# A change to a kernel

A Trainium2 kernel in raw Bass. Each change is traced through the code before it is run; then its result is given, and at the end why.

## The inputs

From the reference program:

~~~python
D_MODEL = 1024
BATCH = 1
SEQ = 512
DEPTH = 2
HEAD_DIM = 64
D_MIX = D_MODEL
DN_HEADS = 6
DN_WIDTH = DN_HEADS * HEAD_DIM
FX_HEADS = 6
FX_WIDTH = FX_HEADS * HEAD_DIM
POOL_GROUPS = 4
POOL_WIDTH = D_MIX - DN_WIDTH - FX_WIDTH
POOL_GROUP_DIM = POOL_WIDTH // POOL_GROUPS
POOL_WINDOWS = (2, 4, 8, 16)
CONV_WIDTH = 4
DN_CHUNK = 64
FX_BLOCK = 128
D_FF = 2816
N_EXPERTS = 8
TOP_K = 2
D_FF_EXPERT = 1536
N_DENSE = (DEPTH + 1) // 2
N_MOE = DEPTH // 2
EPS = 1e-6
N_IN = 4 * DN_WIDTH + 2 * DN_HEADS + 3 * FX_WIDTH + FX_HEADS + POOL_WIDTH
F32 = jnp.float32
DEPTH_2 = 1
CHUNK = 64
N_MEM = 256
A_HEADS = 8
A_HEAD_DIM = 64
A_WIDTH = A_HEADS * A_HEAD_DIM
DECAY_LORA = 64
AAA_LORA = 64
GATE_LORA = 128
LNX_EPS = 64e-5
B_BLOCKS = 8
B_WIDTH = 512
B_BLOCK_DIM = B_WIDTH // B_BLOCKS
B_CONV = 4
LRU_C = 8.0
X_HEADS = 4
X_HEAD_DIM = D_MODEL // X_HEADS
FFN_CONV = 3
NORM_EPS = 1e-6
RWKV_COLS = 3 * A_WIDTH + DECAY_LORA + AAA_LORA + GATE_LORA
_drawn_inputs = setup_inputs
def setup_inputs(seed=0):
    out = dict(first_inputs(seed))
    for name, value in second_inputs(seed + 1).items():
        if name != "x":
            out[name + "_2"] = value
    return out
def setup_inputs(seed=0):
    import zlib
    import numpy as np
    out = dict(_drawn_inputs(seed))
    spreads = {}
    factors = {'fx_qnorm': 3.849,
     'fx_knorm': 3.444,
     'b_in_2': 2.725,
     'k_k_2': 8.0,
     'k_a_2': 3.254,
     'lnx_g_2': 4.09,
     'lnx_b_2': 8.0,
     'conv_b_b_2': 3.892,
     'b_rg_a_2': 8.0,
     'b_rg_x_2': 8.0,
     'norm_x_g_2': 8.0,
     'norm_mem_g_2': 7.849,
     'ffn_conv_b_2': 33.618,
     'norm_ffn_g_2': 8.0}
    for name, (base, spread) in spreads.items():
        noise = np.random.default_rng([zlib.crc32(name.encode()), seed]).standard_normal(out[name].shape)
        drawn = base * np.exp(spread * noise) if base else spread * noise
        out[name] = __import__('jax').numpy.asarray(drawn.astype(out[name].dtype))
    for name, factor in factors.items():
        out[name] = (out[name] * factor).astype(out[name].dtype)
    return out
~~~

## The kernel

This version passes the check below. Parts that the changes do not touch are left out, as marked.

~~~python
import math
from contextlib import ExitStack
import concourse.bass as bass
from concourse import mybir
F32 = mybir.dt.float32
F32R = mybir.dt.float32r
ALU = mybir.AluOpType
ACT = mybir.ActivationFunctionType
AX = mybir.AxisListType
P = 128
T = 512
D = 1024
DT = D // P
TT = T // P
HD = 64
CH = 64
NCH = T // CH
EPS = 1e-6
BANK = 512
SLOT = 3 * DT * P
EARLY, EARLY_AT = DT // 2 * 3 * P, 223_200
class Machine:
    def __init__(self, nc, ins, out):
        self.nc, self.ins, self.out = nc, ins, out
        self.columns = {}
        self.phases = 0
        self.all_banks = None
        self.free_sems, self.cleared_sems = [], []
    def name(self, what):
        self.phases += 1
        return f"{what}_{self.phases}"
# ... lines 32 to 37 stand in the diff
        self.m, self.nc, self.what, self.sems, self.tensors = m, m.nc, m.name(what), [], 0
    def sb(self, name, shape, dt=F32):
        self.tensors += 1
        return self.enter_context(self.nc.sbuf_tensor(f"{self.what}_{self.tensors}_{name}", shape, dt))
    def banks(self):
        return self.m.all_banks
    def sem(self, name):
        s = self.m.free_sems.pop() if self.m.free_sems else self.nc.alloc_semaphore(f"{name}_{self.what}_{len(self.sems)}")
        self.sems.append(s)
        return s
    def __exit__(self, *error):
        result = super().__exit__(*error)
        if error[0] is None and self.sems:
            for s in self.sems:
                self.nc.gpsimd.sem_clear(s)
            self.m.free_sems += self.m.cleared_sems
            self.m.cleared_sems = self.sems
        return result
class Part:
    def __init__(self, sync=None, gpsimd=None, tensor=None, scalar=None, vector=None, start=None, first_tap=None, taps=None,
                 squares=None, sums=None, root=None, scaled=None, steps=None, opened=None):
        self.sync, self.gpsimd, self.tensor, self.scalar, self.vector = sync, gpsimd, tensor, scalar, vector
        self.start, self.first_tap, self.taps, self.squares, self.sums = start, first_tap, taps, squares, sums
        self.root, self.scaled, self.steps, self.opened = root, scaled, steps, opened
def k_major(w):
    return w.rearrange("(k p) n -> p k n", p=P)
def row_params(m):
    rows, i = [], m.ins
    def vectors(names, ap, n, width=P, twice=False):
        src = ap.rearrange("(k p) -> k p", p=width)
        rows.append((names, src, n // width, width, twice))
    layers = lambda name: [f"{name}_{l}" for l in range(2)]
    flat = lambda ap: ap.rearrange("a n -> (a n)")
    vectors(layers("norm1"), flat(i["norm1"]), D)
    vectors(layers("norm2"), flat(i["norm2"]), D)
    vectors([f"dn_conv_{l}_{j}" for l in range(2) for j in range(4)], i["dn_conv"].rearrange("l j n -> (l j n)"), 9 * P)
    vectors(layers("dn_onorm"), flat(i["dn_onorm"]), HD, HD, True)
    vectors(layers("fx_qnorm"), flat(i["fx_qnorm"]), HD, HD, True)
    vectors(layers("fx_knorm"), flat(i["fx_knorm"]), HD, HD, True)
    vectors(layers("pool_scale"), flat(i["pool_scale"]), 2 * P)
    vectors(layers("a_log"), flat(i["dn_a_log"]), 6, 6)
    vectors(layers("dt_bias"), flat(i["dn_dt_bias"]), 6, 6)
    vectors(layers("f_bias"), flat(i["fx_f_bias"]), 6, 6)
    for name, n in (("norm_mix_g", D), ("norm_x_g", D), ("norm_mem_g", D), ("norm_ffn_g", D), ("b_in", 4864),
                    ("mu_shift", 1792), ("w0", 512), ("a0", 512), ("k_k", 512), ("k_a", 512), ("lnx_g", 512),
                    ("lnx_b", 512), ("conv_b_b", 512), ("b_rg_a", 512), ("b_rg_x", 512), ("lru_lambda", 512),
                    ("ffn_conv_b", 2816)):
        vectors([name], i[name + "_2"][0], n)
    vectors(["norm_final_g"], i["norm_final_g_2"], D)
    vectors(["r_k"], i["r_k_2"][0].rearrange("h d -> (h d)"), 512)
    vectors([f"conv_b_w_{j}" for j in range(4)], flat(i["conv_b_w_2"][0]), 512)
    vectors([f"ffn_conv_w_{j}" for j in range(3)], flat(i["ffn_conv_w_2"][0]), 2816)
    return rows
def setup_phase(m, persist):
    nc = m.nc
    params = row_params(m)
    total = sum(len(names) * n for names, _, n, _, _ in params)
    stages = -(-total // P)
    m.early = Early(m, EARLY_AT)
    m.ident = persist.sb("ident", [P, P])
    m.ones = persist.sb("ones", [P, P])
    m.pair_ones = persist.sb("pair_ones", [P, P])
    m.params = persist.sb("params", [P, stages * P])
    m.xT = persist.sb("xT", [P, DT, T])
    m.eps = persist.sb("eps", [P, 1])
    m.eye = persist.sb("eye", [P, CH])
    m.hi_at = -(-nc.sbuf_base // 32) * 32
    m.act_hi = persist.sb("act_hi", [P, DT, T], F32R)
    m.lo_at = -(-nc.sbuf_base // 32) * 32
    m.act_lo = persist.sb("act_lo", [P, DT, T], F32R)
    mask_buffers(m, persist)
    with Phase(m, "setup") as ph:
        stage = ph.sb("stage", [P, stages, P])
        xs, rows = ph.sb("xs", [P, TT, D]), ph.sb("rows", [P, 3 * P])
        ps = ph.banks()
        zeroed, filled, const, masked = ph.sem("zeroed"), ph.sem("filled"), ph.sem("const"), ph.sem("masked")
        x_landed = [ph.sem(f"x_landed{t}") for t in range(TT)]
        turned, copied_even, copied_odd = ph.sem("turned"), ph.sem("copied_even"), ph.sem("copied_odd")
        block = ph.enter_context(nc.Block())
        places, at = [], 0
# ... lines 118 to 128 left out
        def _(pool):
            pool.memset(stage[:, :, :], 0.0).then_inc(zeroed, 1)
            pool.memset(m.ident[:, :], 0.0).then_inc(const, 1)
# ... lines 132 to 138 left out
            pool.affine_select(out=m.ident[:, :], in_=m.ident[:, :], compare_op=ALU.not_equal, fill=1.0, base=0,
# ... lines 140 to 151 left out
        def _(pe):
            pe.wait_ge(const, 7)
            for t in range(TT):
                pe.wait_ge(x_landed[t], 16)
                for k in range(DT):
                    last = pe.transpose(ps[:, k, t * P:(t + 1) * P], xs[:, t, k * P:(k + 1) * P], m.ident[:, :])
# ... lines 158 to 160 left out
            for s in range(stages):
                pe.wait_ge(copied_odd if s % 2 else copied_even, s // 2 + 1)
                pe.transpose(ps[:, s, 0:P], stage[:, s, :], m.ident[:, :]).then_inc(turned, 1)
# ... lines 164 to 182 left out
    def __init__(self, m, ph, ps, x, gain, hi, lo, n=T, full=None, rstd=None, keep=None):
# ... lines 184 to 255 left out
        self.tiles, self.hi, self.lo = tiles, hi, lo
# ... lines 257 to 325 left out
        kt, width, at = sources[0].shape[1], sum(src.shape[2] for src in sources), 0
# ... lines 327 to 336 left out
        self.after, self.tiles_a_group = after, tiles_a_group
# ... lines 338 to 347 left out
        tiles = self.half(q)
# ... lines 349 to 370 left out
def dense_phase(m, make_jobs, what="dense", first=None, then=None, slot_size=SLOT):
    nc = m.nc
    with Phase(m, what) as ph:
# ... lines 374 to 376 left out
        ps = ph.banks()
# ... lines 378 to 392 left out
        at = [[0, 0], [0, 0]]
# ... lines 394 to 450 left out
        def walk(eng, split_group, empty, before, then, at_first, after_second, extra, opened=None):
# ... lines 452 to 558 left out
        def _(pe):
# ... lines 560 to 603 left out
            if first:
                turn_identity(m, pe, ps[:, bank(0, 0), 0:P], 8)
            for j, job in enumerate(jobs):
                def body(i, k, j=j, job=job):
# ... lines 608 to 629 left out
                    for tiles, f in [(tiles, f) for tiles in passes for f in range(job.nf)]:
# ... lines 631 to 655 left out
                        for t in tiles:
# ... lines 657 to 663 left out
                            cols = slice(at * P, (at + 1) * P)
                            begin, end = t == passes[0][0], t == passes[-1][-1]
                            pe.matmul(out, lo[:, t, cols], x_hi, start=begin, stop=False)
                            pe.matmul(out, hi[:, t, cols], x_lo, start=False, stop=False)
                            last = pe.matmul(out, hi[:, t, cols], x_hi, start=False, stop=end)
# ... lines 669 to 714 left out
    half = 11
# ... lines 716 to 725 left out
    m.before = persist.sb("before", [P, CH])
# ... lines 727 to 756 left out
        for half in halves:
# ... lines 758 to 760 left out
    for half in halves:
# ... lines 762 to 768 left out
        for half in halves:
# ... lines 770 to 776 left out
def chunk_phase(m, r):
# ... lines 778 to 780 left out
    with Phase(m, "chunk") as ph:
# ... lines 782 to 784 left out
        ps = ph.banks()
# ... lines 786 to 793 left out
        rows = lambda k: slice(k * HD, (k + 1) * HD)
        chunk = lambda t, half: slice(t * P + half * CH, t * P + (half + 1) * CH)
        cols = lambda p, k: slice(p * P + k * HD, p * P + (k + 1) * HD)
# ... lines 797 to 827 left out
        def _(pe):
# ... lines 829 to 840 left out
            def from_v(p):
# ... lines 842 to 845 left out
                for k, half, t in by_chunk:
                    last = pe.matmul(at(5, half, k, t), ak[rows(half), p, k, t, :], r.v_tok[rows(half), t, cols(p, k)],
                                     start=True, stop=True)
                last.then_inc(z_full, 1)
                for k, half, t in by_half:
                    last = pe.matmul(at_two(6, k, half, t), r.v_tok[rows(half), t, cols(p, k)], qk[rows(half), p, k, t, :],
# ... lines 852 to 892 left out
            with pe.Fori(0, L - 2) as i:
                for p in range(pairs):
# ... lines 895 to 897 left out
                    turn_identity(m, pe, ps[:, (p + 1) % 4, 0:P], 1)
# ... lines 899 to 907 left out
            for p in range(pairs):
# ... lines 909 to 911 left out
                for k, half, t in by_half:
                    last = pe.matmul(at_two(2 * (p % 2), k, half, t), r.a_tok[rows(half), t, cols(p, k)], xt[rows(half), p, k, t, :],
# ... lines 914 to 971 left out
def scan_and_read_phase(m, r, then):
# ... lines 973 to 977 left out
    with Phase(m, "scan") as ph:
        ps = ph.banks()
        u_full, u_new, s_full, s_dec, s_new, crossed, inside = (
            {x: ph.sem(f"{s}_{x}") for x in chains} for s in ("u_full", "u_new", "s_full", "s_dec", "s_new", "crossed", "inside"))
        held = ph.sb("held", [P, pairs, HD])
        block = ph.enter_context(nc.Block())
        rows = lambda k: slice(k * HD, (k + 1) * HD)
# ... lines 985 to 999 left out
        def _(pe):
# ... lines 1001 to 1006 left out
            def across(c, x):
# ... lines 1008 to 1011 left out
                last.then_inc(crossed[x], 1)
# ... lines 1013 to 1041 left out
            for c in range(1, NCH):
# ... lines 1043 to 1046 left out
                if c > 1:
                    pe.wait_ge(crossed["odd"], c - 1)
# ... lines 1049 to 1056 left out
                pe.wait_ge(crossed["even"], c)
# ... lines 1058 to 1061 left out
            pe.wait_ge(crossed["odd"], NCH - 1)
# ... lines 1063 to 1098 left out
def turn_part(m, ph, ps, pairs, n=T, banks=8):
    nt = n // P
    tiles = [(src, dst, tile) for src, dst, k in pairs for tile in range(k)]
    turned, kept = ph.sem("turned"), ph.sem("kept")
    def tensor(pe):
        for k, (src, _, tile) in enumerate(tiles):
            if k >= banks:
                pe.wait_ge(kept, k - banks + 1)
            for t in range(nt):
                last = pe.transpose(ps[:, k % banks, t * P:(t + 1) * P], src[:, tile, t * P:(t + 1) * P], m.ident[:, :])
# ... lines 1109 to 1134 left out
    return Job(groups, nf, load, hi if hi is not None else m.act_hi, lo if lo is not None else m.act_lo, dve, n=more.get("n", T))
def add_job(m, w, ps, nf=2):
# ... lines 1137 to 1149 left out
def woven_phase(m, what, make_groups, first, make_aside):
    nc = m.nc
    with Phase(m, what) as ph:
# ... lines 1153 to 1156 left out
        ps = ph.banks()
# ... lines 1158 to 1168 left out
        bank = lambda g: 4 * (g % 2)
# ... lines 1170 to 1238 left out
        def _(pe):
            turn_identity(m, pe, ps[:, bank(0), 0:P], 8)
# ... lines 1241 to 1298 left out
def dn_aside(m, ph, ps, taken, l, mix, s, r, fx):
# ... lines 1300 to 1308 left out
    row = [ph.sb(f"row{q}", [P, T]) for q in range(2)]
# ... lines 1310 to 1327 left out
    def gpsimd(pool):
# ... lines 1329 to 1350 left out
        for o in range(0, P, 32):
            pool.tensor_copy(r.row_of_head[o:o + 32, :], m.ident[o:o + 32, o:o + 6]).then_inc(rows_done, 1)
# ... lines 1353 to 1377 left out
    def keep(act, n, dst, p, bank=7):
# ... lines 1379 to 1518 left out
        for rows, total in ((slice(0, HD), into), (slice(HD, P), src)):
# ... lines 1520 to 1597 left out
    def turn(pe, src, p, bank=7):
        for t in range(TT):
            last = pe.transpose(ps[:, bank, t * P:(t + 1) * P], src[:, p, t * P:(t + 1) * P], m.ident[:, :])
# ... lines 1601 to 1668 left out
def forget_attention_part(m, ph, ps, r, fx, masked):
# ... lines 1670 to 1721 left out
    def turn_back(pe, n):
# ... lines 1723 to 1726 left out
        for i in range(j, TT):
            last = pe.transpose(ps[:, 6, i * P:(i + 1) * P], prob[:, TT * (h % 2) + i, j * P:(j + 1) * P], m.ident[:, :])
# ... lines 1729 to 1739 left out
    def tensor(pe, n):
        if n == -1:
            for p in range(3):
                if p >= 2:
                    pe.wait_ge(v_kept, p - 1)
                for t in range(TT):
                    last = pe.transpose(ps[:, 4 + p % 2, t * P:(t + 1) * P], v[:, p, t * P:(t + 1) * P], m.ident[:, :])
# ... lines 1747 to 1809 left out
def dn_core_phase(m, layer, r, fx, ready, then):
    nc = m.nc
    pairs, L = 3, 6
    with Phase(m, "core") as ph:
# ... lines 1814 to 1817 left out
        ps = ph.banks()
# ... lines 1819 to 1832 left out
        rows = lambda k: slice(k * HD, (k + 1) * HD)
        chunk = lambda t, half: slice(t * P + half * CH, t * P + (half + 1) * CH)
        cols = lambda p, k: slice(p * P + k * HD, p * P + (k + 1) * HD)
# ... lines 1836 to 1877 left out
        def _(pe):
# ... lines 1879 to 1905 left out
            turn_identity(m, pe, ps[:, 7, 0:P], 9)
# ... lines 1907 to 1975 left out
            for p in range(pairs):
# ... lines 1977 to 1979 left out
                for k, half, t in by_half:
                    last = pe.matmul(at_two(0, k, half, t), r.a_tok[rows(half), t, cols(p, k)], xt[rows(half), p, k, t, :],
# ... lines 1982 to 1986 left out
                for k, half, t in by_chunk:
                    last = pe.matmul(at(2 + p % 2, half, k, t), xt[rows(half), p, k, t, :], r.z_tok[rows(half), t, cols(p, k)],
# ... lines 1989 to 1991 left out
            for c in range(NCH):
# ... lines 1993 to 2008 left out
                for p in range(pairs):
                    for k in range(2):
                        last = pe.matmul(ps[rows(k), 2 + c % 2, p * HD:(p + 1) * HD], r.bd_tok[o:o + CH, t, cols(p, k)],
                                         r.u_tok[o:o + CH, t, cols(p, k)], start=p == 0, stop=p == pairs - 1, skip_group_check=True)
                last.then_inc(s_full, 1)
                attention.tensor(pe, SCAN + 2 * c + 1)
            def within(p):
# ... lines 2016 to 2018 left out
                for t in range(TT):
                    for k in range(2):
                        for half in range(2):
                            last = pe.matmul(at_two(b, k, half, t), r.u_tok[rows(half), t, cols(p, k)], r.qb[rows(half), p, k, t, :],
# ... lines 2023 to 2203 left out
def gate_sources(m, l, rows=slice(0, DT)):
# ... lines 2205 to 2303 left out
def route_phase(m, route, x_tok, x_rows, place, lists, table, slots, spare, piece):
# ... lines 2305 to 2307 left out
    with Phase(m, "route") as ph:
# ... lines 2309 to 2323 left out
        tiles, begin, end = (ph.sb(n, [P, 1]) for n in ("tiles", "begin", "end"))
        limits, more = (ph.sb(n, [P, LIMITS]) for n in ("limits", "more"))
        mine, shift, before = (ph.sb(n, [P, N]) for n in ("mine", "shift", "before"))
        RUN, PROB, NTH, ONE = (slice(32 * q, 32 * q + E) for q in range(4))
        DEEP = 3 * 32 + E
        ps = ph.banks()
# ... lines 2330 to 2393 left out
        def _(pe):
            def turn(n):
# ... lines 2396 to 2398 left out
                for k in range(4):
                    last = pe.transpose(ps[:, 2 + n % RING, k * P:(k + 1) * P], h[:, 4 * half + k, t * P:(t + 1) * P], m.ident[:, :])
# ... lines 2401 to 2411 left out
            for t in range(TT):
                of_tile = slice(t * QUAD, t * QUAD + E)
                last = pe.transpose(ps[:, 4 + t, 0:E], by_expert[of_tile, :], m.ident[of_tile, of_tile])
# ... lines 2415 to 2423 left out
            turn_identity(m, pe, ps[:, 1, 0:P], TURNS[0])
            pe.wait_ge(v_done, STEPS["prob"])
            for b, src in ((0, chosen), (7, chosen), (1, prob)):
                for t in range(TT):
                    last = pe.transpose(ps[0:E, b, t * P:(t + 1) * P], src[:, t, :], m.ident[:, :])
# ... lines 2429 to 2431 left out
            pe.wait_ge(v_done, STEPS["tiles"])
# ... lines 2433 to 2436 left out
            turn_identity(m, pe, ps[:, 5, 0:P], TURNS[1])
# ... lines 2438 to 2499 left out
            assert n == STEPS["tiles"]
# ... lines 2501 to 2523 left out
def experts_phase(m, x_rows, y_rows, place, lists, table, slots, spare, piece, then):
# ... lines 2525 to 2532 left out
        for half in group:
# ... lines 2534 to 2545 left out
    with Phase(m, "experts") as ph:
# ... lines 2547 to 2563 left out
        ps = ph.banks()
# ... lines 2565 to 2699 left out
        def _(dve):
# ... lines 2701 to 2726 left out
            picks(slice(0, 1))
            keep_list(0)
            rest_half(0, 0, 0)
            rest_half(0, 0, 1)
            rest_gathered(0)
            with dve.Fori(0, items(dve)) as i:
                for v in range(U):
                    if v in (2, 4, 6):
                        dve.wait_ge(silu_o_done, i * PAIRS + v // 2)
                        dve.wait_ge(raw_used, i * HALVES + (HALVES + 2 * v))
                        dve.tensor_tensor(h_o[:, :], h_o[:, :], ps[:, 5, 0:P], ALU.mult).then_inc(h_done, 1)
                    rest_half(i, v + 1, 0)
                    rest_half(i, v + 1, 1)
                    if v == 0:
                        dve.wait_ge(list_kept, i * 2 + 2)
                        dve.wait_ge(y_kept_second, i + 1)
                        dve.wait_ge(y_kept_first, i + 1)
                        dve.wait_ge(yo_kept, i * 2 + 2)
                        dve.tensor_copy(slot_weight[:, :], of_slot[:, :, 1]).then_inc(weighed, 1)
                        picks(bass.ds(i + 1, 1))
                    if v == 3:
                        dve.scalar_tensor_tensor(out=way_back[:, 0:2], in0=of_slot[:, :, 2], scalar=0.0, in1=spare[:, :],
                                                 op0=ALU.is_equal, op1=ALU.mult).then_inc(way_step, 1)
                        dve.wait_ge(way_step, i * 3 + 1)
                        dve.tensor_tensor(way_back[:, 0:2], way_back[:, 0:2], of_slot[:, :, 2], ALU.add).then_inc(way_step, 1)
                        dve.wait_ge(way_step, i * 3 + 2)
                        dve.scalar_tensor_tensor(out=way_back[:, 2:4], in0=way_back[:, 1:2].to_broadcast([P, 2]), scalar=float(DT),
                                                 in1=piece[:, :], op0=ALU.mult, op1=ALU.add).then_inc(way_step, 1)
                        dve.wait_ge(way_step, i * 3 + 3)
                        dve.wait_ge(y_free, i + 1)
                        dve.tensor_copy(way_of_slot[:, 1:3], way_back[:, 2:4])
                        dve.tensor_copy(way_of_slot[:, 0:1], way_back[:, 0:1]).then_inc(way_made, 1)
                        dve.wait_ge(weighed, i + 1)
                        dve.wait_ge(rows_landed, i * 32 + 32)
                        keep_list(i + 1)
                    if v < A and v % 2:
                        j = v // 2
                        dve.wait_ge(used, i * U + (v + 3))
                        dve.wait_ge(silu_done, i * PAIRS + (j + 2))
                        dve.tensor_tensor(h[:, :], h[:, :], ps[:, 1, :], ALU.mult)
                    if v in (2, 4, 6):
                        j = v // 2 - 1
                        dve.wait_ge(ht_rounded, i * PAIRS + (j + 1))
                        dve.tensor_tensor(ht_lo[:, 4 * j:4 * j + 4, :], four(2 + j % 2), ht_hi[:, 4 * j:4 * j + 4, :].bitcast(F32),
                                          ALU.subtract).then_inc(ht_done, 1)
                    if v == U - 2:
                        rest_gathered(i + 1)
                dve.wait_ge(used, i * U + (U + 2))
                dve.tensor_scalar(y[:, BANK:D], ps[:, 7, :], slot_weight[:, 0:1], None, ALU.mult).then_inc(y_kept_second, 1)
                dve.wait_ge(raw_used, i * HALVES + (HALVES + 2 * U))
                dve.tensor_scalar(y_o[:, 1, :], ps[:, 5, 0:P], slot_weight[:, 1:2], None, ALU.mult).then_inc(yo_kept, 1)
            for n in range(2 * TT):
                t = n % TT
                cols = slice(t * P, (t + 1) * P)
                if n >= TT:
                    dve.wait_ge(tile_added, n - TT + 1)
                dve.wait_ge(tile_turned, n + 1)
                dve.tensor_tensor(m.xT[:, :, cols], m.xT[:, :, cols], ps[:, 2 * t:2 * t + 2, :].rearrange("p b (d n) -> p (b d) n", n=P),
                                  ALU.add).then_inc(tile_added, 1)
        @block.tensor
        def _(pe):
            def list_slots(n):
                pe.wait_ge(picked, n * TT + TT)
                for t in range(TT):
                    pe.matmul(ps[:, 3, 0:3], pick[:, t, 0:P], lists[:, t, bass.ds(n, 1), :], start=t == 0, stop=t == TT - 1)
                for t in range(TT):
                    last = pe.matmul(ps[:, 3, 3:6], pick[:, t, P:PICKED], lists[:, t, bass.ds(n, 1), :], start=t == 0, stop=t == TT - 1)
                last.then_inc(listed, 1)
            def turn_rows(n):
                pe.wait_ge(rows_landed, n * 32 + 32)
                for b in range(2):
                    for d in range(4 * b, 4 * b + 4):
                        last = pe.transpose(ps[:, b, (d % 4) * P:(d % 4 + 1) * P], xg[:, d * P:(d + 1) * P], m.ident[:, :])
                    last.then_inc(xg_turned, 1)
                for d in range(DT):
                    last = pe.transpose(ps[:, 3, d * QUAD:(d + 1) * QUAD], xg_o[:, d * P:(d + 1) * P], m.ident[0:QUAD, 0:QUAD])
                last.then_inc(xg_turned, 1)
            pe.nop().then_inc(used, 2)
            pe.nop().then_inc(raw_used, HALVES)
            pe.nop().then_inc(h_turned, 1)
# ... lines 2807 to 2813 stand in the diff
                    pe.wait_ge(h_done, i * PAIRS + (j + 2))
                    pe.wait_ge(ht_done, i * PAIRS + (j + 1))
                    if j == 1:
                        pe.wait_ge(list_kept, i * 2 + 4)
                    for a in range(4):
                        pe.transpose(ps[:, 2 + j % 2, a * P:(a + 1) * P], h[:, a * P:(a + 1) * P], m.ident[:, :])
                    pe.transpose(ps[:, 5, 0:P], h_o[:, :], m.ident[:, :]).then_inc(h_turned, 1)
                def rest_of_slots(v, x, first, begin, end):
                    kt = DT if v < A else 6
                    bank = 4 + (v % 2 if v < A else down_units[v - A][0])
                    for k in range(kt):
                        q, at = k // (kt // 2), k % (kt // 2) * BANK
                        for c in range(4):
                            last = pe.matmul(ps[c * QUAD:(c + 1) * QUAD, bank, 0:P], x[:, first + k, :],
                                             raw[ring_of(2 * v + q)][:, at + c * P:at + (c + 1) * P],
                                             start=begin and k == 0, stop=end and k == kt - 1, skip_group_check=True)
                        if at == (kt // 2 - 1) * BANK:
                            last.then_inc(raw_used, 1)
                def place_in(v):
                    if v < A:
                        return 0, True, True
                    part = down_units[v - A][1]
                    return 6 * part, part == 0, part == 1
                for v in range(U):
                    slot = v % 2
                    kt = DT if v < A else 6
                    first, begin, end = place_in(v)
                    if v == 0:
                        pe.wait_ge(xg_done, i * 3 + 3)
                    if v < A:
                        pe.wait_ge(h_done if v % 2 else silu_done, i * PAIRS + (v // 2 + 1))
                        out, lhs = ps[:, v % 2, :], (xg_hi, xg_lo)
                    else:
                        half, part = down_units[v - A]
                        if part == 0:
                            pe.wait_ge(y_kept_second if half else y_kept_first, i + 1)
                            pe.wait_ge(ht_done, i * PAIRS + 4)
                        else:
                            pe.wait_ge(ht_done, i * PAIRS + PAIRS + 2)
                        out, lhs = ps[:, 6 + half, :], (ht_hi, ht_lo)
                    for k in range(kt):
                        if k % (kt // 2) == 0:
                            pe.wait_ge(split, i * (2 * U) + (2 * v + k // (kt // 2) + 5))
                        cols = slice(k * BANK, (k + 1) * BANK)
                        pe.matmul(out, lhs[1][:, first + k, :], w_hi[slot][:, cols], start=begin and k == 0, stop=False)
                        pe.matmul(out, lhs[0][:, first + k, :], w_lo[slot][:, cols], start=False, stop=False)
                        last = pe.matmul(out, lhs[0][:, first + k, :], w_hi[slot][:, cols], start=False, stop=end and k == kt - 1)
                    last.then_inc(used, 1)
                    if v == 1:
                        pe.wait_ge(yo_kept, i * 2 + 2)
                    if v in (3, 5, 7):
                        pe.wait_ge(silu_o_done, i * PAIRS + v // 2)
                        pe.wait_ge(ho_done, i * PAIRS + v // 2)
                    if v % 2:
                        for w in (v - 1, v):
                            rest_of_slots(w, xo if v < A else ho, *place_in(w))
                    if v == 2:
                        list_slots(i + 1)
                    if v in (2, 4, 6):
                        turn(v // 2 - 1)
                    if v == A + 1:
                        turn_rows(i + 1)
            n = items(pe)
            pe.wait_ge(xg_done, n * 3 + 3)
            for c in range(2):
                for t in range(TT):
                    if not c and t == TT - 2:
                        pe.wait_ge(yo_kept, n * 2 + 2)
                    if not c and t == TT - 1:
                        pe.wait_ge(y_kept_first, n + 1)
                        pe.wait_ge(y_kept_second, n + 1)
                    pe.wait_ge(back_landed[c][t], 16)
                    if c:
                        pe.wait_ge(tile_added, t + 1)
                    for d in range(DT):
                        last = pe.transpose(ps[:, 2 * t + d // 4, (d % 4) * P:(d % 4 + 1) * P], rows_in[c][t][:, d * P:(d + 1) * P], m.ident[:, :])
                    last.then_inc(tile_turned, 1)
def moe_phase(m, route, then):
    x_rows = m.nc.dram_tensor("x_rows", [T, D], F32).ap()
    y_rows = m.nc.dram_tensor("y_rows", [3 * T, D], F32).ap()
# ... lines 2894 to 2904 left out
        self.m, self.gain, self.rstd, self.weights, self.rows = m, gain, rstd, weights, rows
# ... lines 2906 to 2923 left out
    def tensor(self, pe, ps, n, steps=range(DT)):
# ... lines 2925 to 2954 left out
    bank = lambda n: n % 6
# ... lines 2956 to 2965 left out
        for half in (slice(0, HD), slice(HD, P)):
# ... lines 2967 to 3056 left out
        tiles = parts[n]
# ... lines 3058 to 3077 left out
        ps = ph.banks()
# ... lines 3079 to 3140 left out
def lora_part(m, ph, ps, rw, ld, a, g, lora):
# ... lines 3142 to 3145 left out
    def tensor(pe):
        pe.wait_ge(lora.landed, 48)
        for n in range(12):
            q, j = place(n)
            cols = slice(j * P, (j + 1) * P)
            if n >= 6:
                pe.wait_ge(kept, n - 5)
            lhs, rhs = ((wa[0:HD, cols], rw[0:HD, 12, :]), (wa[HD:P, cols], rw[HD:P, 12, :]), (wg[:, cols], rw[:, 13, :]))[q]
# ... lines 3154 to 3183 left out
        self.m, self.r, self.k, self.a, self.kk, self.b, self.rows = m, rw[:, 0:4], rw[:, 4:8], a, kk, b, bonus_rows
        self.one_less = ph.sb("one_less", [P, 4])
        self.sums = ps[:, self.BANK0:self.BANK0 + 4, :]
# ... lines 3187 to 3255 left out
        before = chunks(e[:, :, :])[:, :, :, 0:CH - 1].rearrange("p j c t -> p (j c) t")
# ... lines 3257 to 3266 left out
def rw_scale_and_turn_phase(m, rw, run, e, kk, b, bd, kd, v, r, side):
    N = 4
    with Phase(m, "rw_scale") as ph:
        ps = ph.banks()
# ... lines 3271 to 3273 left out
        tiles = [(v, r.v_tok, j, 0) for j in range(N)] + [(kk, r.a_tok, j, 1) for j in range(N)]
# ... lines 3275 to 3287 left out
        def _(pe):
            for n, (src, _, j, steps) in enumerate(tiles):
# ... lines 3290 to 3295 left out
                for t in range(TT):
                    last = pe.transpose(ps[:, n % 6, t * P:(t + 1) * P], src[:, j, t * P:(t + 1) * P], m.ident[:, :])
# ... lines 3298 to 3310 left out
def rw_out_part(m, ph, ps, y, v, bonus, g, sq, hi, lo, rows, mem_hi, mem_lo, scratch):
# ... lines 3312 to 3318 left out
    bank = lambda j: ps[:, ASIDE_BANKS[j], :]
# ... lines 3320 to 3333 left out
    def tensor(pe, job, group, f):
# ... lines 3335 to 3342 left out
        if (job, group, f) == (3, 1, 1):
            for k in range(DT):
                for t in range(2):
                    if k == 0:
                        pe.wait_ge(mem_scaled, t + 1)
                    last = pe.transpose(mem_bank(k)[:, t * P:(t + 1) * P], rows[:, t, k * P:(k + 1) * P], m.ident[:, :])
# ... lines 3349 to 3413 left out
    part.load_memory, part.lo_done, part.tiles = load_memory, lo_done, N
# ... lines 3415 to 3446 left out
            all_rows = s.sb("rows", [P, RW + 4 + 4 + 8, T])
# ... lines 3448 to 3454 left out
def recurrent_part(m, all_rows, rw, bonus, g, kkb, rstd):
# ... lines 3456 to 3459 left out
    if True:
        with Phase(m, "recur") as s:
# ... lines 3462 to 3492 left out
            with Phase(m, "qb") as s5:
# ... lines 3494 to 3496 left out
                r.qa_t = lambda rows, p, cols: all_rows[rows, p:p + to_keys + 1:to_keys, cols]
# ... lines 3498 to 3571 left out
def cross_attention_phase(m, q, k, v_tok, o_t, then):
    nc = m.nc
    H, M = 4, 256
    with Phase(m, "cross") as ph:
        prob, prob_t = ph.sb("prob", [P, 2, TT, M]), ph.sb("prob_t", [P, 2, 2, T])
        top, total = ph.sb("top", [P, 2, TT]), ph.sb("total", [P, 2, TT])
        ps = ph.banks()
# ... lines 3579 to 3586 left out
        def _(pe):
# ... lines 3588 to 3594 left out
            def turn(h):
                pe.wait_ge(normed, TT * (h + 1))
                for j in range(2):
                    if h:
                        pe.wait_ge(kept, 2 * (h - 1) + j + 1)
                    for i in range(TT):
                        last = pe.transpose(ps[:, 4 + j, i * P:(i + 1) * P], prob[:, h % 2, i, j * P:(j + 1) * P], m.ident[:, :])
# ... lines 3602 to 3701 left out
    half = 11
# ... lines 3703 to 3756 left out
def final_phase(m, x, last):
    nc = m.nc
    sq, h = last.sq, last.h
    with Phase(m, "final") as ph:
        root_tok = ph.sb("root_tok", [P, TT])
        rows = ph.sb("rows", [P, TT, D])
        ps = ph.banks()
# ... lines 3764 to 3767 left out
        cols = lambda half: slice(half * BANK, (half + 1) * BANK)
        LATE = range(last.EARLY, DT)
        @block.scalar
        def _(act):
# ... lines 3772 to 3778 left out
            for n in range(0, 2 * TT, 2):
                half, t = pieces[n]
                act.wait_ge(turned, n + 1)
                act.activation(rows[:, t, cols(half)], ps[:, n, :], ACT.Copy, scale=root_tok[:, t:t + 1]).then_inc(copied_even, 1)
        @block.tensor
        def _(pe):
            def turn(n):
                half, t = pieces[n]
                for k in range(4):
                    if t == 0 and 4 * half + k in LATE:
                        pe.wait_ge(weighted, 4 * half + k - last.EARLY + 1)
                    one = pe.transpose(ps[:, n, k * P:(k + 1) * P], h[:, 4 * half + k, t * P:(t + 1) * P], m.ident[:, :])
# ... lines 3791 to 3803 left out
        def _(dve):
# ... lines 3805 to 3813 left out
            for n in range(1, 2 * TT, 2):
                half, t = pieces[n]
                dve.wait_ge(turned, n + 1)
                dve.tensor_scalar(rows[:, t, cols(half)], ps[:, n, :], root_tok[:, t:t + 1], None, ALU.mult).then_inc(copied_odd, 1)
        @block.sync
        def _(sp):
            for n, (half, t) in enumerate(pieces):
                sp.wait_ge(copied_odd if n % 2 else copied_even, n // 2 + 1)
                sp.dma_start(m.out[0, t * P:(t + 1) * P, cols(half)], rows[:, t, cols(half)]).then_inc(stored, 16)
# ... lines 3823 to 3825 left out
        m.all_banks = keep.enter_context(m.nc.psum_tensor("psum", [P, 8, BANK], F32))
# ... lines 3827 to 3849 left out
~~~

## The check

Each version is built for the chip and then run in the instruction-level simulator with its race detector on. The run must end, and the outputs must be finite and agree with the reference within bounds. A version can fail by a data race, a semaphore race, a deadlock, NaN or inf, wrong values, a read of memory that it has not written, or a refusal by the build. The simulator fills memory that was never written with NaN and refuses most reads of bytes that still belong to an earlier tile.

## Change 1, to the kernel above

~~~diff
--- before.py
+++ after.py
@@ -32,6 +32,11 @@
 def turn_identity(m, pe, out, n):
     for _ in range(n):
         pe.transpose(out, m.ident[:, :], m.ident[:, :])
+def identity_quarters(m, pe, out, n):
+    half = P // 2
+    for k in range(n):
+        rows, cols = slice(k % 2 * half, (k % 2 + 1) * half), slice(k // 2 % 2 * half, (k // 2 % 2 + 1) * half)
+        pe.matmul(out[cols, 0:half], m.ident[rows, rows], m.ident[rows, rows], start=True, stop=True)
 class Phase(ExitStack):
     def __init__(self, m, what):
         super().__init__()
@@ -2807,7 +2812,8 @@
             pe.nop().then_inc(silu_done, 1)
             turn_identity(m, pe, ps[:, 7, 0:P], 6)
             list_slots(0)
-            turn_identity(m, pe, ps[:, 7, 0:P], 56)
+            identity_quarters(m, pe, ps[:, 7, 0:P], 33)
+            turn_identity(m, pe, ps[:, 7, 0:P], 45)
             turn_rows(0)
             with pe.Fori(0, items(pe)) as i:
                 def turn(j):
~~~

### Trace

1. Hunk 1 adds `identity_quarters`, which issues `n` fp32 matmuls on 64-row and 64-column slices of `m.ident` into `out[cols, 0:half]`. Hunk 2 changes the start of the experts phase's tensor program: `turn_identity(m, pe, ps[:, 7, 0:P], 56)` becomes 33 quarter matmuls into bank 7 followed by 45 full transposes into bank 7. No semaphore, tag or buffer is added.

2. Are the operands legal? `half = 64`. `m.ident[rows, rows]` is [64, 64] and starts at partition 0 or 64 for both stationary and moving, so K = 64, M = 64, N = 64. The output is `ps[cols, 7, 0:64]`, fp32, 256 bytes in one bank, starting at partition 0 or 64. The Trainium skill on the TensorEngine takes the row tile from the operands' start partition and the column tile from the output's start partition; 0 and 64 are both allowed. The shapes fit.

3. Who writes `m.ident`? It is built in `setup_phase` by `pool.memset` and `affine_select`, and the setup tensor program waits on `pe.wait_ge(const, 7)`. The slices lie inside the [128, 128] tile, and `turn_identity(..., 6)` just before reads the whole of it. No unwritten byte is read.

4. Does another engine touch bank 7 meanwhile? The DVE reads it at `dve.tensor_scalar(y[:, BANK:D], ps[:, 7, :], ...)` only after `dve.wait_ge(used, i * U + (U + 2))`. With the preset of 2 from `pe.nop().then_inc(used, 2)`, that needs all U units of trip 0, which follow `turn_rows(0)`. The first real accumulation there comes from `out, lhs = ps[:, 6 + half, :]` with `begin` true on part 0, so stale bits left by the quarters are cleared and stale data is overwritten. The readers of bank 7 in `turn_identity`'s old place are unchanged. Values are not at risk.

5. Counts: the inserted instructions carry no `then_inc` and the removed ones carried none. `listed` still rises in `list_slots(0)` before the quarters, and `turn_rows(0)` still waits on `rows_landed`. No wait loses its partner.

6. Run the loop by hand. k = 0: rows 0:64, cols 0:64. k = 1: rows 64:128, cols 0:64. k = 2: rows 0:64, cols 64:128. k = 3: rows 64:128, cols 64:128. k = 16 repeats k = 0, k = 17 repeats k = 1. k = 32, the last, is rows 0:64, cols 0:64.

7. Take the pair k = 0 and k = 1. Both write `ps[0:64, 7, 0:64]`: the same bank, the same quadrants 0 and 1, the same columns. Their operands come from partitions 0 to 63 and 64 to 127, so they sit in two different row tiles of one tiling. Is anything ordering the two writes? Both are on the tensor queue, and between them there is no wait and no semaphore.

8. Can queue order close that? The Trainium skill on the TensorEngine says that matmuls complete in program order, yet row tiles run at the same time, a few ns apart, so completion order does not separate the streams of writes. The Trainium skill on PSUM says that different row tiles must not access one bank at the same time, that software has to keep them apart, and that two TensorE writes from different row tiles of one tiling mode into one bank and quadrant raise `PSUM_COLLISION` from 4 fp32 columns upward. Here each matmul writes 64 columns.

9. Does the pattern keep clear by another means, such as the column tile? Only from k = 1 to k = 2 do both row and column tile change, which gives quadrants 2 and 3 instead. The pairs (0,1), (2,3), (4,5) up to (30,31) each keep `cols` and flip `rows`, so sixteen adjacent pairs collide.

10. Compare the scan in `dn_core_phase`: `ps[rows(k), 2 + c % 2, ...]` with operands at `o:o + CH`. That code gives consecutive chunks different banks; the line computing `o` is left out, so this only illustrates a separation which the new helper lacks. It closes nothing in its favour.

11. The transition to full work: the 45 transposes of `turn_identity` use all 128 rows, so they share row groups with every quarter and are not a separate concurrent row tile. The six before, through `list_slots(0)` into bank 3, are full-row too. No second fault appears there.

12. Weighing: shapes, operands, semaphores and values hold. The remaining fault is step 7's, an unordered pair of writes from two row tiles into one bank and quadrant, present on every schedule because no wait or explicit drain stands between the instructions. The forecast is that the race detector reports a PSUM bank conflict at the first pair of quarters; what leaves doubt is whether it treats two tensor instructions as ordered by their queue.

Verdict before the run: it fails with a data race (chance of passing: 24 in 100).

### Result

The version failed with a data race.

~~~text
PsumBankConflict: PSUM bank conflict (core 0): PE WRITE(psum) and the earlier PE WRITE(psum) both use PSUM bank 7, partitions 0-31, and nothing orders them: the earlier instruction is PE instruction #6047 and engine PE is only synchronized with PE instructions through #6032. PSUM collision: two Tensor Engine matmuls from different row tiles (stationary operands at SBUF partitions 0 and 64, tiling mode 64x64) write the same PSUM bank quadrant (partitions 0-63 and 0-63) without ordering. The PE array runs different row tiles of one tiling mode concurrently; on trn2 this is NRT error 1004 (PSUM_COLLISION) at 4 or more fp32 columns per matmul and silently wrong sums at 1-2 columns.
Prior Instruction I-11539 :  PE Matmult out=[dt.float32@psum_set+3584:[[4096, 64], [1, 64]]] in=[dt.float32@keep_1_1_ident_set:[[128, 64], [1, 64]], dt.float32@keep_1_1_ident_set:[[128, 64], [1, 64]]] start_tensor_calc=True stop_tensor_calc=True tile_size=(64, 64) tile_position=(0, 0) 
Current Instruction I-11540 :  PE Matmult out=[dt.float32@psum_set+3584:[[4096, 64], [1, 64]]] in=[dt.float32@keep_1_1_ident_set+8256:[[128, 64], [1, 64]], dt.float32@keep_1_1_ident_set+8256:[[128, 64], [1, 64]]] start_tensor_calc=True stop_tensor_calc=True tile_size=(64, 64) tile_position=(64, 0) 
~~~

## Trying a fix

Step 7 already found it: instructions I-11539 and I-11540 are k = 0 and k = 1, at `tile_position` (0, 0) and (64, 0), both writing bank 7 on partitions 0-63. A repair must give each row tile its own bank.

~~~diff
--- before.py
+++ after.py
@@ -37,5 +37,5 @@
     for k in range(n):
         rows, cols = slice(k % 2 * half, (k % 2 + 1) * half), slice(k // 2 % 2 * half, (k // 2 % 2 + 1) * half)
-        pe.matmul(out[cols, 0:half], m.ident[rows, rows], m.ident[rows, rows], start=True, stop=True)
+        pe.matmul(out[k % 2][cols, 0:half], m.ident[rows, rows], m.ident[rows, rows], start=True, stop=True)
 class Phase(ExitStack):
     def __init__(self, m, what):
@@ -2813,5 +2813,5 @@
             turn_identity(m, pe, ps[:, 7, 0:P], 6)
             list_slots(0)
-            identity_quarters(m, pe, ps[:, 7, 0:P], 33)
+            identity_quarters(m, pe, (ps[:, 7, 0:P], ps[:, 6, 0:P]), 33)
             turn_identity(m, pe, ps[:, 7, 0:P], 45)
             turn_rows(0)
~~~

Rows 0:64 now write only bank 7 and rows 64:128 only bank 6, so no two quarters from different row tiles share a bank. Bank 6 first serves `ps[:, 6 + half, :]`, whose `begin` matmul overwrites, and its reader likely waits on `used`, as that of bank 7 does. The new risk is an early user of bank 6 in left-out lines; `y_kept_first` makes that unlikely. Counts and space are unchanged. Chance of passing: 92 in 100.

The patched version passed the check.

The passing run confirms that the row-tile conflict is gone and that early writes to bank 6 disturb nothing the check covers, which the forecast had left to left-out lines. The patched version was not run on a chip. It cures the fault and keeps all 33 quarters, with no wait added. "A repair must give each row tile its own bank" is too strong: separate quadrants, or a wait, would also do.

## Why change 1 failed

The deciding rule is in the message and in the PSUM page of the Trainium skill: row tiles of one tiling mode run concurrently, so queue order alone does not separate their writes into one bank and quadrant. Before the change, full transposes of all 128 rows filled this place, a single row tile, for which queue order is enough. A chip would be harmed: the 64 columns written exceed the 4 at which error 1004 is measured.

The trace in hindsight. Steps 7 and 8 decided it. Step 9 has a false sentence: "Only from k = 1 to k = 2 do both row and column tile change". Both change at every odd-to-even step, such as k = 3 to k = 4, sixteen times in k = 0 to 32. Its sixteen adjacent colliding pairs recount correctly. The result settles step 12's doubt: the checker does not treat the tensor queue as ordering two row tiles. Step 10 touched the left-out line for `o` but rested nothing on it. The patched version passed, so the check found no second fault behind the first.

To carry over. When small matmuls are packed into the PE array, list for each the operand start partition, the output bank and the output partitions. Two different row tiles of one tiling mode must not write one bank and quadrant without a wait or an explicit drain between them, since tensor queue order does not separate them.
